# A change to a kernel

A Trainium2 kernel in raw Bass. Each change is traced through the code before it is run; then its result is given, and at the end why.

## The inputs

From the reference program:

~~~python
D_MODEL = 1024
BATCH = 1
SEQ = 256
DEPTH = 1
SSM_WIDTH = D_MODEL // 2
SSM_GROUP = 16
SSM_GROUPS = SSM_WIDTH // SSM_GROUP
SSM_STATE = 64
DT_MIN = 1e-3
DT_MAX = 1e-1
ATTN_HEADS = 8
HEAD_DIM = 64
ATTN_WIDTH = ATTN_HEADS * HEAD_DIM
MOBA_BLOCK = 256
MOBA_TOPK = 3
Q_CHUNK = 64
ROPE_THETA = 500000.0
ROT_DIM = HEAD_DIM // 4
IN_WIDTH = SSM_WIDTH + 3 * ATTN_WIDTH + 2 * D_MODEL
N_EXPERTS = 32
TOP_K = 4
D_FF = D_MODEL
SWIGLU_LIMIT = 7.0
SWIGLU_ALPHA = 1.702
EXPERT_ROWS = 256
RMS_EPS = 1e-5
kernel_name = 'hybrid_s5_moba_moe_block'
_drawn_inputs = setup_inputs
def setup_inputs(seed: int = 0) -> dict:
    key = jax.random.key(seed)
    ks = jax.random.split(key, 32)
    f32 = jnp.float32
    L, D, G, P, C = DEPTH, D_MODEL, SSM_GROUPS, SSM_STATE, SSM_GROUP
    def nrm(k, shape, scale):
        return jax.random.normal(k, shape, f32) * scale
    u01 = jax.random.uniform(ks[8], (L, G), f32)
    return {
        'x': nrm(ks[0], (BATCH, SEQ, D), 1.0),
        'c': nrm(ks[1], (BATCH, D), 1.0),
        'w_ada': nrm(ks[2], (L, D, 6 * D), D ** -0.5),
        'b_ada': nrm(ks[3], (L, 6 * D), 0.01),
        'g_mix': 1.0 + nrm(ks[4], (L, D), 0.01),
        'w_in': nrm(ks[5], (L, D, IN_WIDTH), D ** -0.5),
        'ssm_a_re': -0.5 + nrm(ks[6], (L, G, P), 0.01),
        'ssm_a_im': math.pi * jnp.arange(P, dtype=f32) + nrm(ks[7], (L, G, P), 0.01),
        'ssm_log_dt': math.log(DT_MIN) + u01 * (math.log(DT_MAX) - math.log(DT_MIN)),
        'ssm_b_re': nrm(ks[9], (L, G, P, C), (2 * C) ** -0.5),
        'ssm_b_im': nrm(ks[10], (L, G, P, C), (2 * C) ** -0.5),
        'ssm_c_re': nrm(ks[11], (L, G, C, P), (2 * P) ** -0.5),
        'ssm_c_im': nrm(ks[12], (L, G, C, P), (2 * P) ** -0.5),
        'ssm_d': nrm(ks[13], (L, SSM_WIDTH), 1.0),
        'w_glu': nrm(ks[14], (L, SSM_WIDTH, 2 * D), SSM_WIDTH ** -0.5),
        'w_attn_o': nrm(ks[15], (L, ATTN_WIDTH, D), ATTN_WIDTH ** -0.5),
        'w_out': nrm(ks[16], (L, D, D), D ** -0.5),
        'g_ffn': 1.0 + nrm(ks[17], (L, D), 0.01),
        'w_router': nrm(ks[18], (L, D, N_EXPERTS), D ** -0.5),
        'b_router': nrm(ks[19], (L, N_EXPERTS), 0.01),
        'w_gu': nrm(ks[20], (L, N_EXPERTS, D, 2 * D_FF), D ** -0.5),
        'b_gu': nrm(ks[21], (L, N_EXPERTS, 2 * D_FF), 0.01),
        'w_down': nrm(ks[22], (L, N_EXPERTS, D_FF, D), D_FF ** -0.5),
        'b_down': nrm(ks[23], (L, N_EXPERTS, D), 0.01),
        'g_final': 1.0 + nrm(ks[24], (D,), 0.01),
    }
def setup_inputs(seed=0):
    import zlib
    import numpy as np
    out = dict(_drawn_inputs(seed))
    spreads = {}
    factors = {'g_mix': 6.193,
     'ssm_a_re': 64.0,
     'ssm_log_dt': 20.947,
     'ssm_b_re': 22.472,
     'ssm_b_im': 32.195,
     'ssm_c_re': 25.152,
     'ssm_c_im': 22.018,
     'b_gu': 40.565,
     'b_down': 56.534,
     'g_final': 33.396,
     'ssm_a_im': 5.989,
     'g_ffn': 6.719,
     'b_router': 6.316}
    for name, (base, spread) in spreads.items():
        noise = np.random.default_rng([zlib.crc32(name.encode()), seed]).standard_normal(out[name].shape)
        drawn = base * np.exp(spread * noise) if base else spread * noise
        out[name] = jnp.asarray(drawn.astype(out[name].dtype))
    for name, factor in factors.items():
        out[name] = (out[name] * factor).astype(out[name].dtype)
    return out
~~~

## The kernel

This version passes the check below. Parts that the changes do not touch are left out, as marked.

~~~python
from contextlib import ExitStack
import numpy as np
import concourse.bass as bass
from concourse import mybir
F32 = mybir.dt.float32
I32 = mybir.dt.int32
ALU = mybir.AluOpType
ACT = mybir.ActivationFunctionType
AX = mybir.AxisListType
P = 128
D = 1024
T = 256
TT = T // P
KD = D // P
W = D // 2
# ... lines 16 to 20 left out
CAP = 64
# ... lines 22 to 37 left out
RUN = 4
# ... lines 39 to 68 left out
def build(nc, x, c, w_ada, b_ada, g_mix, w_in, a_re, a_im, log_dt, b_re, b_im, c_re, c_im, ssm_d,
          w_glu, w_attn_o, w_out, g_ffn, w_router, b_router, w_gu, b_gu, w_down, b_down, g_final,
# ... lines 71 to 74 left out
    def sem(name):
        return ctx.enter_context(nc.semaphore(name))
    ring = sb("ring", [P, SLOTS, SLOT])
    x_tok = sb("x_tok", [P, TT, D])
    xn_tok = sb("xn_tok", [P, TT, D])
    hT = sb("hT", [P, KD, T])
    cst = sb("cst", [P, C_ALL])
    ones = sb("ones", [P, P])
# ... lines 83 to 87 left out
    condb = sb("condb", [P, KD, 32])
# ... lines 89 to 91 left out
    at = [0]
# ... lines 93 to 101 left out
    v_tok = cut(TT * W).rearrange("p (i n) -> p i n", i=TT)
# ... lines 103 to 106 left out
    gaT = xn_tok[:, :, :].rearrange("p i d -> p (i d)").rearrange("p (m t) -> p m t", m=KD)
# ... lines 108 to 110 left out
    gate_mix, gate_ffn = gates[:, 0:D], gates[:, D:D + D // 2]
# ... lines 112 to 122 left out
    mx = sb("mx", [P, 2, 8])
    identb, maskb = (condb[:, :, :].rearrange("p k n -> p (k n)").bitcast(BF16)[:, P * j:P * j + P] for j in range(2))
# ... lines 125 to 139 left out
    def stored(k):
        return slice(P * (2 * (k % RUN) + k // RUN), P * (2 * (k % RUN) + k // RUN) + P)
# ... lines 142 to 161 left out
    late = hT.rearrange("p k t -> p (k t)")
    gate, up, sig, act_ = (late[:, 512 * j:512 * j + 512] for j in range(4))
    squares = tmp.rearrange("p r n -> p (r n)")
    actT = tmp[:, 0, :].rearrange("p (j h s) -> p j h s", j=4, h=2)
    ysb = tmp[:, 1, :]
    pick = ptmp[:, 0:TT * CAP // 2].bitcast(BF16).rearrange("p (i s) -> p i s", i=TT)
# ... lines 168 to 174 stand in the diff
    wr = probs[:, 0:256].rearrange("p (k e) -> p k e", k=KD)
    rt = probs[:, 256:640].rearrange("p (j i e) -> p j i e", j=6, i=TT)
    lg = probs[:, 640:704].rearrange("p (i e) -> p i e", i=TT)
    brt = probs[:, 704:736]
    shift_row = lg[0:1, 0, :]
    top = probs[:, 736:752].rearrange("p (i n) -> p i n", i=TT)
# ... lines 181 to 184 left out
    slotI = sb("slotI", [P, COLS])
    itab = sb("itab", [1, 48], I32)
    icnt = sb("icnt", [1, 2], I32)
    ps = ctx.enter_context(nc.psum_tensor("ps", [P, 8, 512], F32))
    gfin = [ps[:, b, :] for b in (2, 4)]
    arrived = [sem(f"arrived{s}") for s in range(SLOTS)]
# ... lines 191 to 197 stand in the diff
        Cblk1_set BT_up CT0_up CT1_up BT_sb CT0_sb CT1_sb phases modrow_sb modT_up mod1_sb sq1 xn1 xT_up
        hD_sb hA_sb proj_sb bu_up scanned xs_set xs_read rot_up rot_read rope_set sc_up negmax expd probs
        probsT_up probsT_sb o_up o_sb mod2_sb row_up row_sb y_skip gelu sig_ga sig_gb sigb_set ya_set
        yb_used merged out_up x1 sq2 xn2 x2T_up h2_sb logit_up top_set ex_set sel_set pos_up pos_sb pos_half rT_up
        rT_sb extra_set cum_up hot_set item_up item_sb hotb_set pick_set hg_up hg_sb gated sig_set
        act_set y_sb pw_up pw_sb pwT_set actT_up actT_sb comb_up comb_add sq3 fin_out
        curve_set angle_set pick_half hg_half up_c gate_s xh_set xr_set xm_set rstd_set
        x_split scale1_set turn turned row_max sqsum2 lnD lnA lnP
        cond_half ada_used Bsum_set mask_set phase_hi scale2_set hgl_up hgl_sb sums_set""".split()
    S = {n: sem(n) for n in names}
# ... lines 208 to 214 left out
    def square(eng, link, n, own):
        a, b = ecos[:, own, n // 2:n // 2 + 1], esin[:, own, n // 2:n // 2 + 1]
        c1, s1 = ecos[:, own, n + 1:n + 2], esin[:, own, n + 1:n + 2]
        link(eng.tensor_tensor(c1, a, a, ALU.mult))
        link(eng.tensor_tensor(s1, b, b, ALU.mult))
        link(eng.tensor_tensor(ecos[:, own, n:n + 1], c1, s1, ALU.subtract))
        link(eng.tensor_tensor(c1, a, b, ALU.mult))
        link(eng.tensor_tensor(esin[:, own, n:n + 1], c1, c1, ALU.add))
    def double(eng, link, n, own, scratch):
        w = min(ST // 2, 512 // n)
        for s in range(own.start, own.stop, w):
# ... lines 226 to 235 left out
    LOW, HIGH = slice(0, ST // 2), slice(ST // 2, ST)
    def first_phase(eng, link, own):
        link(eng.memset(ecos[:, own, 0:1], 1.0))
        link(eng.memset(esin[:, own, 0:1], 0.0))
        link(eng.tensor_copy(ecos[:, own, 1:2], sprm[:, 1, own].unsqueeze(2)))
        link(eng.tensor_copy(esin[:, own, 1:2], sprm[:, 2, own].unsqueeze(2)))
# ... lines 242 to 246 left out
    order = several("first", 0, 1, 2, 3) + several("in", 0, 2) + several("first", 4, 5, 6, 7) + several("in", 1, *range(3, 15))
# ... lines 248 to 251 left out
    use_order = several("first", 0, 1, 2, 3) + several("in", 0) + several("first", 4, 5, 6, 7) + several("in", 2, 1, *range(3, 16))
    use_order += several("ao", 0, 1) + several("glu", 0, 1, 2, 3) + several("out", 0, 1, 2, 3)
    done = {o: n + 1 for n, o in enumerate(use_order)}
    USED = len(use_order)
    def source(kind, n):
        if kind == "first":
            half, sc, k4 = n // 4, n % 4 // 2, n % 2
            return ada[:, 4 * k4:4 * k4 + 4, D * sc + W * half:D * sc + W * half + W]
        if kind == "ada":
            return ada[:, n % KD:n % KD + 1, 2 * D * (1 + n // KD):2 * D * (2 + n // KD)]
        if kind == "in":
            return win[:, 4 * (n % 2):4 * (n % 2) + 4, W * (n // 2):W * (n // 2) + W]
        if kind == "ao":
            return wao[:, :, W * n:W * n + W]
        if kind == "glu":
            j = (0, 2, 1, 3)[n]
            return glu[:, :, W * j:W * j + W]
        return wo[:, 2 * n:2 * n + 2, :]
    PROJ_BANK = (0, 2, 0, 2, 0, 0, 0, 4)
    ROT_BANK = (2, 0)
    MOD_BANK = {1: 6, 2: 2}
    LAST_BANK = (6, 0)
    GU_PIECES, DN_PIECES = 4, 2
# ... lines 275 to 280 stand in the diff
        return ring[:, at_slot(n), :]
    def four(n):
        return ring[:, n:n + 4, :].rearrange("p s n -> p (s n)")
    gu_slots = [mixer_at, four(0), phases_at, four(8)]
    dn_slots = [four(4)[:, 2 * SLOT * j:2 * SLOT * j + 2 * SLOT] for j in range(2)]
    def gu_slot(par, j):
        return gu_slots[2 * par + j // 2].rearrange("p (k n) -> p k n", k=RUN)[:, 2 * (j % 2):2 * (j % 2) + 2, :]
# ... lines 288 to 291 left out
    with nc.Block() as block:
        @block.sync
        def _(sp):
            sp.dma_start(rows[R_C:R_C + KD, :], c.rearrange("a (k p) -> (a k) p", p=P)).then_inc(S["rows_in"], 16)
            sp.dma_start(ident, const[:, C_ID:C_ID + P]).then_inc(S["rows_in"], 16)
            sp.dma_start(x_tok[:, :, :], x[0].rearrange("(i p) d -> p i d", p=P)).then_inc(S["x_in"], 16)
            def wait_free(n):
                if n >= SLOTS:
                    kind, number = order[n - SLOTS]
                    if kind == "ada":
                        sp.wait_ge(S["ada_used"], number + 1)
                    else:
                        sp.wait_ge(w_used, done[kind, number])
            def load_piece(n):
# ... lines 306 to 308 left out
                sp.dma_start(slot(n, src.shape[1]), src).then_inc(arrived[n % SLOTS], 16)
            def gu_rows(e):
                return w_gu[0, bass.ds(e, 1)].rearrange("e (a p b) n -> p (e a) b n", p=P, b=RUN)
            def dn_rows(e):
                return w_down[0, bass.ds(e, 1)].rearrange("e (h p q) n -> p (e h) q n", h=2, p=P)
            def load_gu(e, par, a):
                sp.dma_start(gu_slots[2 * par + a].rearrange("p (k n) -> p k n", k=RUN), gu_rows(e)[:, a]).then_inc(gu_in[GU_PIECES * par + 2 * a], 16)
            def fine_gu(e, par, j):
                b = 2 * (j % 2)
                sp.dma_start(gu_slot(par, j), gu_rows(e)[:, j // 2, b:b + 2]).then_inc(gu_in[GU_PIECES * par + j], 16)
            def load_dn(e, j):
                sp.dma_start(dn_slot(j), dn_rows(e)[:, j]).then_inc(dn_in[j], 16)
            def gu_row(e, par, j, b, s):
                k = 2 * (j % 2) + b
                sp.dma_start(gu_slot(par, j)[:, b:b + 1, :], gu_rows(e)[:, j // 2, k:k + 1]).then_inc(s, 16)
            def dn_two(e, j, b, s):
                sp.dma_start(dn_slot(j)[:, 2 * b:2 * b + 2, :], dn_rows(e)[:, j, 2 * b:2 * b + 2]).then_inc(s, 16)
            def half_gu(e, j, b):
                gu_row(e, e, j, b, gu_in[GU_PIECES * e + j])
            def half_dn(j, b):
                dn_two(0, j, b, dn_in[j])
            for n in range(place["in", 3] + 1):
                load_piece(n)
            sp.dma_start(cst[:, P:], const[:, P:]).then_inc(S["const_in"], 16)
            for r, (b, cc) in enumerate(((b_re, c_re), (b_im, c_im))):
                sp.dma_start(b_in[:, r], b[0].rearrange("(s q) p c -> (q p) s c", q=2)).then_inc(S["const_in"], 16)
                sp.dma_start(c_in[:, r], cc[0].rearrange("(m g) c p -> (g c) m p", m=KW)).then_inc(S["const_in"], 16)
            for n in range(place["in", 3] + 1, place["glu", 0]):
                load_piece(n)
            sp.wait_ge(S["sc_up"], HEADS // 2)
# ... lines 339 to 341 left out
            sp.wait_ge(S["xs_read"], KW)
# ... lines 343 to 345 left out
            sp.wait_ge(w_used, done["ao", 1])
# ... lines 347 to 352 left out
            for j in range(4):
                wait_free(PRE + 4 + j)
                half_dn(j // 2, j % 2)
            sp.wait_ge(S["merged"], 2)
            half_gu(1, 0, 0), half_gu(1, 0, 1), half_gu(1, 1, 1)
            for j in range(4):
# ... lines 359 to 364 stand in the diff
                    load_gu(e, par, a)
            def next_dn(i, e, part=range(DN_PIECES)):
                for j in part:
                    sp.wait_ge(w_used, i * PASS + (USED - PASS + GU_PIECES + j + 1))
                    load_dn(e, j)
            def next_fine_gu(e, par, part=range(GU_PIECES)):
# ... lines 371 to 381 stand in the diff
                next_gu(2 * q + 1, 2 * q + 1, 1)
                next_dn(2 * q, 2 * q)
            with sp.Fori(AHEAD, HALF_AHEAD) as q:
                next_gu(2 * q, 2 * q, 0, (0,))
                next_dn(2 * q - 1, 2 * q - 1)
                next_gu(2 * q, 2 * q, 0, (1,))
                next_gu(2 * q + 1, 2 * q + 1, 1, (0,))
                next_dn(2 * q, 2 * q)
                next_gu(2 * q + 1, 2 * q + 1, 1, (1,))
            with sp.Fori(HALF_AHEAD, COARSE // 2) as q:
                next_dn(2 * q - 1, 2 * q - 1)
                next_gu(2 * q, 2 * q, 0)
                next_dn(2 * q, 2 * q)
                next_gu(2 * q + 1, 2 * q + 1, 1)
            next_dn(COARSE - 1, COARSE - 1)
            next_gu(COARSE, COARSE, 0)
            next_dn(COARSE, COARSE)
            for e in range(COARSE + 1, EXPERTS - 1):
                next_fine_gu(e, e % 2)
                next_dn(e, e)
            z = EXPERTS - 1
            next_fine_gu(z, 1, (0, 1, 2))
            sp.wait_ge(w_used, z * PASS + (USED - 2 * PASS + GU_PIECES))
            gu_row(z, 1, 3, 0, gu_in[GU_PIECES + 3]), gu_row(z, 1, 3, 1, last_gu_in)
            next_dn(z, z, (0,))
            sp.wait_ge(w_used, z * PASS + (USED - PASS + GU_PIECES + DN_PIECES))
            dn_two(z, 1, 0, dn_in[1]), dn_two(z, 1, 1, last_dn_in)
            sp.wait_ge(S["item_sb"], 5)
            count = sp.value_load(icnt[0:1, 0:1], min_val=EXPERTS, max_val=ITEMS)
            with sp.If(count > EXPERTS):
                with sp.Fori(EXPERTS // 2, (ITEMS + 1) // 2) as q:
                    for par in range(2):
                        with sp.If(2 * q + par < count):
                            e = sp.value_load(itab[0:1, bass.ds(2 * q + par, 1)], min_val=0, max_val=EXPERTS - 1)
                            next_gu(2 * q + par, e, par)
                            next_dn(2 * q + par, e)
            for i, h in ((0, 0), (0, 1), (1, 0)):
                own = slice(W * h, W * h + W)
                sp.wait_ge(S["fin_out"], 2 * i + h + 1)
                sp.dma_start(out[0, P * i:P * i + P, own], x_tok[:, i, own]).then_inc(S["out_stored"], 16)
            sp.wait_ge(S["out_stored"], 32 * TT)
        @block.tensor
        def _(pe):
            mm = nc.tensor.matmul
# ... lines 426 to 432 left out
            def first_products(a):
                half, sc, k4 = a // 4, a % 4 // 2, a % 2
                w = slot(take("first", a), 4)
                for kk in range(4):
                    k = 4 * k4 + kk
                    for j in range(4):
                        last = mm(ps[32 * j:32 * j + 32, 5 + half, P * sc:P * sc + P], condb[:, k, :], w[:, kk, P * j:P * j + P],
                                  start=(k == 0), stop=(k == KD - 1), skip_group_check=True)
                last.then_inc(w_used, 1)
# ... lines 442 to 446 left out
            def x_columns(half):
                for k in range(4 * half, 4 * half + 4):
                    for i in range(TT):
                        last = nc.tensor.transpose(xT_bank(k)[:, P * i:P * i + P], xn_tok[:, i, P * k:P * k + P], ident)
# ... lines 451 to 469 left out
            def proj(g, h, part=(0, 1, 2, 3), ms=(0, 1, 2, 3)):
# ... lines 471 to 500 left out
                if part[-1] == 3 and ms[-1] == 3:
                    last.then_inc(w_used, 1)
# ... lines 503 to 552 left out
            def scores(p):
# ... lines 554 to 559 left out
                for c0, t0, s1 in ((0, 0, P), (P, P, T)):
                    for h in range(2):
                        a = HD * h
                        mm(ps[:, HEAD_BANK[h], c0:c0 + s1], qT[a:a + HD, p, t0:t0 + P], kT[a:a + HD, p, 0:s1], start=(c0 == 0), stop=False,
                           skip_group_check=True)
# ... lines 565 to 633 left out
            def gate_row(n):
                pe.wait_ge(S["mod2_sb"], n + 1)
                for k in range(KD):
                    t = (GT1, GT2)[n] + k
                    rows, bank = (slice(0, P), 6 + k // 4) if n == 0 else (slice(CAP * (k // 4), CAP * (k // 4) + CAP), 7)
                    own = ps[rows, bank, :].rearrange("p (n b) -> p b n", b=RUN)[:, k % RUN]
                    last = mm(own, mod[:, t:t + 1].to_broadcast([P, rows.stop - rows.start]), ident, start=True, stop=True, skip_group_check=True)
                last.then_inc(S["row_up"], 1)
            for n in range(2):
# ... lines 643 to 652 left out
                last.then_inc(w_used, 1)
# ... lines 654 to 656 left out
            for n, b in enumerate((4, 6, 0, 2)):
# ... lines 658 to 670 left out
                last.then_inc(w_used, 1)
# ... lines 672 to 676 left out
            def gate_up_biases():
                for h in range(2):
                    for b in range(2):
                        own = slice(EXPERTS * b, EXPERTS * b + EXPERTS)
# ... lines 681 to 700 left out
            def router_shift_rows():
                pe.wait_ge(shift_set, 1)
                mm(ps[:, 3, 2 * EXPERTS:3 * EXPERTS], ones[0:1, :], shift_row, start=True, stop=True,
                   skip_group_check=True).then_inc(S["logit_up"], 1)
# ... lines 705 to 729 left out
            for h in range(2):
                for n in range(4):
                    if (h, n) == (0, 2):
                        pe.wait_ge(S["x1"], 1)
# ... lines 734 to 739 left out
                    if (h, n) == (1, 2):
# ... lines 741 to 743 left out
                        position_sums(ones, 0, 1, True, False).then_inc(S["pos_up"], 1)
                    if (h, n) == (1, 3):
                        pe.wait_ge(S["x1"], 2)
                        router_columns(1, range(4))
                    w = slot(place["out", n], 2)
                    for kk in range(2):
                        k = 2 * n + kk
                        last = mm(ps[:, 6 + h, :], mergedT[:, k, P:T], w[:, kk, 512 * h:512 * h + 512],
                                  start=(k == 0), stop=(k == KD - 1))
                    if h == 1:
                        last.then_inc(w_used, 1)
# ... lines 755 to 757 left out
            pe.wait_ge(S["x_split"], 1)
            for f in range(KD):
                for c in range(3):
                    mm(ps[:, 2 + f // 4, CAP * (f % 4):CAP * (f % 4) + CAP], xpart[:, c, 0, stored(f)], pick[:, 0, :],
                       start=(f % 4 == 0 and c == 0), stop=False, skip_group_check=True)
            pe.wait_ge(S["h2_sb"], 2)
            router(1, range(4))
            pe.wait_ge(S["x1"], 3)
# ... lines 766 to 778 left out
            for f in range(KD):
                last = mm(ps[:, 2 + f // 4, CAP * (f % 4):CAP * (f % 4) + CAP], xn_tok[:, 1, stored(f)], pick32,
                          start=False, stop=True, skip_group_check=True)
                if f % 4 == 3:
                    last.then_inc(S["hgl_up" if f == 3 else "hg_up"], 1)
            def expert_counts():
                for i in range(TT):
                    for a in range(0, P, EXPERTS):
                        last = mm(ps[a:a + EXPERTS, 6, 0:1], sel[:, i, :], ones[:, 0:1],
                                  start=(i == 0), stop=(i == TT - 1), skip_group_check=True)
                last.then_inc(S["pos_up"], 1)
            def gather():
                for f in range(KD):
                    for i in range(TT):
                        for c in range(3):
                            last = mm(ps[:, 2, CAP * f:CAP * f + CAP], xpart[:, c, i, stored(f)], pick[:, i, :],
                                      start=(i == 0 and c == 0), stop=(i == TT - 1 and c == 2), skip_group_check=True)
                last.then_inc(S["hg_up"], 1)
            def further_items():
                own = slice(3 * EXPERTS, P)
                pe.wait_ge(S["pos_sb"], 2)
                for j, src in enumerate((rt[:, 1], rt[:, 2])):
                    for i in range(TT):
                        last = mm(ps[own, 3, T * j + P * i:T * j + P * i + P], src[:, i, :], ident, start=True, stop=True,
                                  skip_group_check=True)
                last.then_inc(S["rT_up"], 1)
                pe.wait_ge(S["extra_set"], 1)
                for a in range(0, P, EXPERTS):
                    mm(ps[a:a + EXPERTS, 6, 1:2], cst[0:EXPERTS, C_TRI32:C_TRI32 + EXPERTS], chunk[0:EXPERTS, 3:4], start=True,
                       stop=True, skip_group_check=True)
                mm(ps[0:1, 6, 2:3], ones[0:EXPERTS, 0:1], chunk[0:EXPERTS, 3:4], start=True, stop=True,
                   skip_group_check=True).then_inc(S["cum_up"], 1)
            def item_table():
                own = slice(3 * EXPERTS, P)
                pe.wait_ge(S["hot_set"], 1)
                for i in range(TT):
                    for a in (0, CAP):
                        t = P * i + a
                        mm(ps[a:a + CAP, 4, 16 * i:16 * i + OVER], rowT[:, 0, t:t + CAP], hot[own, 0, EXPERTS:ITEMS], start=True, stop=False,
                           skip_group_check=True)
                        mm(ps[a:a + CAP, 4, 16 * i:16 * i + OVER], ones[own, 0:CAP], hot[own, 1, EXPERTS:ITEMS], start=False, stop=True,
                           skip_group_check=True)
                mm(ps[:, 4, 2 * CAP:2 * CAP + OVER], ones[own, :], hot[own, 1, EXPERTS:ITEMS], start=True, stop=True, skip_group_check=True)
                mm(ps[0:1, 6, 8:8 + ITEMS], cst[:, C_E:C_E + 1], hot[:, 0, 0:ITEMS], start=True, stop=True,
                   skip_group_check=True).then_inc(S["item_up"], 1)
            def positions(i, first):
                if first:
# ... lines 826 to 828 left out
                for h in range(2):
                    last = mm(ps[CAP * h:CAP * h + CAP, 5, :], hotb[3 * EXPERTS:P, :], brow[3 * EXPERTS:P, 0:2 * T],
                              start=True, stop=True, skip_group_check=True)
                last.then_inc(S["pw_up"], 1)
            def combine(i, t):
                if t == 0:
                    pe.wait_ge(S["y_sb"], i)
                    pe.wait_ge(S["pwT_set"], i)
                for h in range(2):
                    pe.wait_ge(S["comb_add"], i * 4 + max(2 * t + h - 1, 0))
# ... lines 839 to 849 stand in the diff
                    pe.wait_ge(S["hotb_set"], i + 1)
                    gate_up_biases()
                    pe.wait_ge(S["hg_sb"], i + 1)
                for j in range(GU_PIECES):
                    if first and j == 1:
                        expert_counts()
                    if first and j == 2:
                        pe.wait_ge(S["hg_sb"], 1)
                    if first and j == 3:
                        further_items()
                    pe.wait_ge(gu_in[GU_PIECES * par + j], odd if j % 2 else turn * 16 + 16)
                    w = gu_slot(par, j)
                    for kk in range(2):
                        if last_expert and j == GU_PIECES - 1 and kk == 1:
                            pe.wait_ge(last_gu_in, 16)
                        for b in range(2):
                            for h in range(2):
                                last = mm(ps[CAP * h:CAP * h + CAP, b, :], hg[:, 2 * j + kk, :],
                                          w[:, kk, D * b + 512 * h:D * b + 512 * h + 512],
                                          start=False, stop=(j == GU_PIECES - 1 and kk == 1), skip_group_check=True)
                    last.then_inc(w_used, 1)
                    if j == 1 and not first:
                        combine(i, 0)
                if not first:
                    combine(i, 1)
                if last_expert:
                    spread_final()
                else:
                    pe.wait_ge(S["pick_set"], i + 2)
                    if first:
                        pe.wait_ge(S["x_split"], TT)
                    gather()
                if first:
# ... lines 883 to 885 left out
                own = slice(2 * EXPERTS, 3 * EXPERTS)
                for h in range(2):
                    last = mm(ps[CAP * h:CAP * h + CAP, 3, :], hotb[own, :], brow[own, 512 * h:512 * h + 512],
                              start=True, stop=False, skip_group_check=True)
                if first:
                    last.then_inc(S["comb_up"], 2 * TT)
                positions(i, first)
# ... lines 893 to 895 left out
                    last = nc.tensor.transpose(ps[:, j // 2, P * (j % 2):P * (j % 2) + P], act_[:, P * j:P * j + P], ident)
                    if j % 2 == 1:
                        last.then_inc(S["actT_up"], 1)
                for j in range(DN_PIECES):
                    pe.wait_ge(dn_in[j], i * 16 + 32)
                    w = dn_slot(j)
# ... lines 902 to 919 stand in the diff
            pe.wait_ge(S["item_sb"], 5)
            count = pe.value_load(icnt[0:1, 0:1], min_val=EXPERTS, max_val=ITEMS)
            for e in range(COARSE + 1, EXPERTS):
                item(e, e % 2, (e + 1) // 2 + 1 - e % 2, last_expert=(e == EXPERTS - 1), odd=FINE_GU + 16 * ((e - COARSE + 1) // 2))
            with pe.If(count > EXPERTS):
                pe.wait_ge(S["pick_set"], EXPERTS + 1)
                gather()
                with pe.Fori(EXPERTS // 2, (ITEMS + 1) // 2) as q:
                    for par in range(2):
                        with pe.If(2 * q + par < count):
                            item(2 * q + par, par, q + 1)
# ... lines 931 to 935 left out
            for t in range(TT):
                for h in range(2):
                    half = slice(CAP * h, CAP * h + CAP)
                    mm(ps[:, LAST_BANK[t] + h, :], pickwT[half, P * t:P * t + P], ysb[half, :], start=True, stop=True).then_inc(S["comb_up"], 1)
        @block.scalar
        def _(act):
# ... lines 942 to 946 left out
            act.dma_start(rows[R_ADA:R_ADA + 2 * KD, :], ada_bias[0:2 * D].rearrange("(k p) -> k p", p=P)).then_inc(more_rows_in, 16)
            act.dma_start(wide_rows[0:8, :], ada_bias[2 * D:6 * D].rearrange("(k p) -> k p", p=RUN * P)).then_inc(more_rows_in, 16)
# ... lines 949 to 962 left out
            for i in range(TT):
                link(nc.scalar.activation(hT[:, 4 * i:4 * i + 4, :].rearrange("p k t -> p (k t)"), x_tok[:, i, :], ACT.Square,
                                          accum_out=stat[:, 0, i:i + 1]))
            nc.scalar.activation(stat[:, 1, :], stat[:, 0, :], ACT.Sqrt, bias=stat[:, 3, 0:1], scale=1.0 / D).then_inc(S["sq1"], 1)
            def first_row_copy(half):
                act.wait_ge(w_used, done["first", 4 * half + 3])
# ... lines 969 to 981 left out
            def projected(g, dst):
                b = PROJ_BANK[g]
                act.wait_ge(w_used, done["in", 2 * g + 1])
                nc.scalar.copy(dst, ps[:, b:b + 2, :].rearrange("p b (m t) -> p (b m) t", t=dst.shape[2])).then_inc(S["proj_sb"], 1)
            def head_pair(p):
                act.wait_ge(S["negmax"], p + 1)
                for h in range(2):
                    for j, (a, b) in enumerate(((0, P), (P, 3 * P))):
                        c = 2 * j + h
                        nc.scalar.activation(prob[:, h, a:b], ps[:, 2 + h, a:b], ACT.Exp, bias=mx[:, p % 2, c:c + 1],
                                             scale=HD ** -0.5, accum_out=mx[:, p % 2, 4 + c:5 + c]).then_inc(S["expd"], 1)
                act.wait_ge(S["sums_set"], p + 1)
                for h in range(2):
                    for j, (a, b) in enumerate(((0, P), (P, 3 * P))):
                        c = 4 + 2 * j + h
                        nc.scalar.activation(prob[:, h, a:b], prob[:, h, a:b], ACT.Copy, scale=mx[:, p % 2, c:c + 1]).then_inc(S["probs"], 1)
# ... lines 998 to 1031 left out
            for j in range(2):
                act.dma_start(brow[EXPERTS * j:EXPERTS * j + EXPERTS, :], b_gu[0, :, D * j:D * j + D]).then_inc(S["late_in"], 16)
# ... lines 1034 to 1044 left out
            def sigmoid_b(h):
                act.wait_ge(w_used, done["glu", 2 * h + 1])
# ... lines 1047 to 1053 left out
            nc.scalar.copy(gate_mix, ps[:, 6:8, :].rearrange("p b n -> p (b n)")).then_inc(S["row_sb"], 1)
            sigmoid_b(1)
            row_copy(2)
            act.wait_ge(S["x1"], 1)
            nc.scalar.activation(squares, x_tok[:, 0, :], ACT.Square, accum_out=stat[:, 0, 0:1]).then_inc(S["sqsum2"], 1)
            act.wait_ge(S["sqsum2"], 1)
            nc.scalar.activation(stat[:, 1, 0:1], stat[:, 0, 0:1], ACT.Sqrt, bias=stat[:, 3, 0:1], scale=1.0 / D).then_inc(S["sq2"], 1)
# ... lines 1061 to 1063 left out
            nc.scalar.activation(halves(xpart[:, 0, 0]), odd_last(x_tok[:, 0, :]), ACT.Copy, scale=stat[:, 2, 0:1]).then_inc(S["xh_set"], 1)
            act.wait_ge(S["xr_set"], 1)
            nc.scalar.copy(xpart[:, 1, 0], xn_tok[:, 0, :]).then_inc(S["xm_set"], 1)
            act.wait_ge(S["x1"], 2)
            nc.scalar.activation(squares[:, 0:512], x_tok[:, 1, 0:512], ACT.Square, accum_out=mx[:, 0, 0:1]).then_inc(S["sqsum2"], 1)
            act.wait_ge(S["sqsum2"], 2)
            nc.scalar.activation(mx[:, 0, 2:3], mx[:, 0, 0:1], ACT.Identity, bias=stat[:, 3, 0:1], scale=1.0 / D).then_inc(S["sqsum2"], 1)
            act.wait_ge(S["x2T_up"], 2)
            nc.scalar.copy(hT[:, 0:4, P:T], ps[:, 4, :].rearrange("p (k t) -> p k t", k=4)).then_inc(S["h2_sb"], 1)
            act.wait_ge(S["x1"], 3)
            nc.scalar.activation(squares[:, 512:1024], x_tok[:, 1, 512:1024], ACT.Square, accum_out=mx[:, 0, 1:2]).then_inc(S["sqsum2"], 1)
            act.wait_ge(S["x2T_up"], 3)
            nc.scalar.copy(hT[:, 4:6, P:T], ps[:, 1, 0:T].rearrange("p (k t) -> p k t", k=2)).then_inc(S["h2_sb"], 1)
            act.wait_ge(S["sqsum2"], 4)
            nc.scalar.activation(stat[:, 1, 1:2], mx[:, 0, 1:2], ACT.Sqrt, bias=mx[:, 0, 2:3], scale=1.0 / D).then_inc(S["sq2"], 1)
            act.wait_ge(S["rstd_set"], 2)
            nc.scalar.activation(halves(xn_tok[:, 1, :]), odd_last(x_tok[:, 1, :]), ACT.Copy, scale=stat[:, 2, 1:2]).then_inc(S["sq2"], 1)
            act.wait_ge(S["sq2"], 3)
            nc.scalar.copy(xpart[:, 0, 1], xn_tok[:, 1, :]).then_inc(S["xh_set"], 1)
            for i in range(TT):
                act.wait_ge(S["top_set"], i + 1)
                nc.scalar.activation(rt[:, 3, i, :], lg[:, i, :], ACT.Exp, bias=rs[:, i, 0:1]).then_inc(S["ex_set"], 1)
            act.wait_ge(S["xr_set"], 2)
            nc.scalar.copy(xpart[:, 1, 1], xn_tok[:, 1, :]).then_inc(S["xm_set"], 1)
# ... lines 1088 to 1095 stand in the diff
                    act.wait_ge(S["gated"], i * 2 + (g + 1))
                    nc.scalar.activation(sig[:, pair], gate[:, pair], ACT.Sigmoid, scale=ALPHA).then_inc(S["sig_set"], 1)
                for j in range(2):
                    act.wait_ge(S["actT_up"], i * 2 + (j + 1))
                    nc.scalar.copy(actT[:, 2 * j:2 * j + 2].rearrange("p j h s -> p (j h s)"),
                                   ps[:, j, 0:T]).then_inc(S["actT_sb"], 1)
                act.wait_ge(S["pw_up"], i + 1)
                if first:
                    act.wait_ge(S["x_split"], TT)
                else:
                    act.wait_ge(S["pwT_set"], i)
                nc.scalar.copy(poswt, ps[:, 5, :]).then_inc(S["pw_sb"], 1)
            item(0, first=True)
            act.wait_ge(S["row_up"], 4)
            nc.scalar.copy(gate_ffn, ps[:, 7, :]).then_inc(S["row_sb"], 1)
            with act.Fori(1, EXPERTS) as i:
                item(i)
            act.wait_ge(S["item_sb"], 5)
            count = act.value_load(icnt[0:1, 0:1], min_val=EXPERTS, max_val=ITEMS)
            with act.If(count > EXPERTS):
                with act.Fori(EXPERTS, ITEMS) as i:
                    with act.If(i < count):
                        item(i)
            nc.scalar.activation(stat[:, 1, :], stat[:, 3, :], ACT.Sqrt).then_inc(S["sq3"], 1)
# ... lines 1120 to 1127 stand in the diff
            act.wait_ge(last_out, 1)
            act.dma_start(out[0, P:T, W:D], x_tok[:, 1, W:D]).then_inc(S["out_stored"], 16)
        @block.gpsimd
        def _(pool):
            nc.gpsimd.memset(ones[:, :], 1.0).then_inc(S["ones_set"], 1)
            link = linker(pool, S["lnP"])
# ... lines 1134 to 1145 left out
            pool.wait_ge(w_used, done["first", 7])
# ... lines 1147 to 1165 left out
        def _(dve):
# ... lines 1167 to 1176 left out
            V.tensor_copy(condb[:, :, :], cond[:, :].unsqueeze(2).to_broadcast([P, KD, 32])).then_inc(S["cond_set"], 1)
# ... lines 1178 to 1188 left out
            def row(j):
# ... lines 1190 to 1192 left out
            V.tensor_tensor(two(row(5)), two(are[:, :]), dtb, ALU.mult).then_inc(S["angle_set"], 1)
            link(V.tensor_tensor(two(row(6)), two(aim[:, :]), dtb, ALU.mult))
            link(V.tensor_scalar(row(8), row(6), 1.0 / TWO_PI, ROUND, ALU.mult, ALU.add))
            link(V.tensor_scalar(row(8), row(8), -ROUND, None, ALU.add))
# ... lines 1197 to 1200 left out
            for part in parts + [rest]:
                link(V.scalar_tensor_tensor(row(6), row(8), -float(part), row(6), ALU.mult, ALU.add))
            V.tensor_scalar(row(6), row(6), float(np.float32(3.1415925)), -float(np.float32(3.1415925)), ALU.min, ALU.max).then_inc(S["angle_set"], 1)
            dve.wait_ge(S["curve_set"], 4)
            link(V.tensor_tensor(row(1), row(7), row(7), ALU.mult))
            link(V.tensor_scalar(row(1), row(1), -2.0, 1.0, ALU.mult, ALU.add))
            link(V.tensor_tensor(row(8), row(0), row(1), ALU.mult))
            link(V.tensor_tensor(row(9), row(0), row(2), ALU.mult))
            link(V.tensor_scalar(row(8), row(8), -1.0, None, ALU.add))
            link(V.tensor_tensor(row(10), are[:, :], are[:, :], ALU.mult))
            link(V.tensor_tensor(row(11), aim[:, :], aim[:, :], ALU.mult))
            link(V.tensor_tensor(row(10), row(10), row(11), ALU.add))
            link(V.reciprocal(row(10), row(10)))
            dve.wait_ge(S["sq1"], 1)
            link(V.reciprocal(stat[:, 2, :], stat[:, 1, :]))
            for i in range(TT):
                V.tensor_scalar(xn_tok[:, i, :], x_tok[:, i, :], stat[:, 2, i:i + 1], None, ALU.mult).then_inc(S["xn1"], 1)
            link(V.tensor_tensor(row(11), row(8), are[:, :], ALU.mult))
            link(V.tensor_tensor(row(12), row(9), aim[:, :], ALU.mult))
            link(V.tensor_tensor(row(11), row(11), row(12), ALU.add))
            link(V.tensor_tensor(row(3), row(11), row(10), ALU.mult))
            dve.wait_ge(more_cols_up, 1)
            V.tensor_copy(cols[:, KD:R_ALL], ps[:, 0, KD:R_ALL]).then_inc(S["cols_sb"], 1)
            link(V.tensor_tensor(row(11), row(9), are[:, :], ALU.mult))
            link(V.tensor_tensor(row(12), row(8), aim[:, :], ALU.mult))
            link(V.tensor_tensor(row(11), row(11), row(12), ALU.subtract))
            V.tensor_tensor(row(4), row(11), row(10), ALU.mult).then_inc(S["ssm_rows"], 1)
# ... lines 1228 to 1265 left out
            def rotary(n):
# ... lines 1267 to 1269 left out
                for b in range(2):
                    t = tmp[:, b, :].rearrange("p (m t) -> p m t", m=2)
                    own = dst[:, 2 * b:2 * b + 2, :]
# ... lines 1273 to 1284 left out
            def recurrence(j):
# ... lines 1286 to 1297 left out
                V.tensor_tensor(t0, br, cs, ALU.mult).then_inc(S["turn"], 1)
                V.tensor_tensor(t1, bi, cs, ALU.mult).then_inc(S["turn"], 1)
                dve.wait_ge(S["turn"], 4 * j + 2)
                V.tensor_tensor(br, br, sn, ALU.mult).then_inc(S["turn"], 1)
                V.tensor_tensor(bi, bi, sn, ALU.mult).then_inc(S["turn"], 1)
                dve.wait_ge(S["turn"], 4 * j + 4)
# ... lines 1304 to 1312 left out
            def largest(p):
                b = p % 2
                dve.wait_ge(S["sc_up"], p + 1)
                V.tensor_reduce(mx[:, b, 0:2], ps[:, 2:4, 0:P], AX.X, ALU.max).then_inc(S["row_max"], 1)
                V.tensor_reduce(mx[:, b, 2:4], ps[:, 2:4, P:3 * P], AX.X, ALU.max).then_inc(S["row_max"], 1)
                dve.wait_ge(S["row_max"], 2 * p + 2)
                V.tensor_scalar(mx[:, b, 0:4], mx[:, b, 0:4], -HD ** -0.5, None, ALU.mult).then_inc(S["negmax"], 1)
            def inverse_sums(p):
                b = p % 2
                dve.wait_ge(S["expd"], 4 * p + 4)
                V.reciprocal(mx[:, b, 4:8], mx[:, b, 4:8]).then_inc(S["sums_set"], 1)
# ... lines 1324 to 1335 left out
            def ada_part(a):
# ... lines 1337 to 1341 left out
                elif a == KD:
                    dve.wait_ge(w_used, done["in", 15])
# ... lines 1344 to 1362 left out
            def attended(h):
                dve.wait_ge(S["sig_gb"], 1)
                dve.wait_ge(w_used, done["ao", h])
# ... lines 1366 to 1399 left out
            def add_rows_of(i, n, width, banks):
# ... lines 1401 to 1403 left out
                V.tensor_tensor(x_tok[:, i, part], x_tok[:, i, part], scr, ALU.add).then_inc(S["x1"], 1)
# ... lines 1405 to 1428 left out
            def expert_of(i):
                V.tensor_copy(hotb, hot[:, 0, bass.ds(i, 1)].to_broadcast([P, CAP])).then_inc(S["hotb_set"], 1)
# ... lines 1431 to 1449 left out
            V.tensor_tensor(xpart[:, 2, 0], xn_tok[:, 0, :], xpart[:, 1, 0], ALU.subtract).then_inc(S["x_split"], 1)
            dve.wait_ge(w_used, USED)
# ... lines 1452 to 1461 left out
            def first_modulated(half):
                f4 = slice(4 * half, 4 * half + 4)
                dve.wait_ge(S["hg_up" if half else "hgl_up"], 1)
                V.tensor_tensor(hg[:, f4, :], ps[:, 2 + half, 0:T].rearrange("p (f s) -> p f s", f=4),
                                scale2[:, f4].unsqueeze(2).to_broadcast([P, 4, CAP]), ALU.mult).then_inc(S["hg_half" if half else "turn"], 1)
                if half:
                    dve.wait_ge(S["hg_half"], 1)
                else:
                    dve.wait_ge(S["turn"], 4 * 2 * KW + 1)
# ... lines 1471 to 1475 left out
            V.tensor_tensor(xn_tok[:, 1, :], xn_tok[:, 1, :], xpart[:, 0, 1], ALU.subtract).then_inc(S["xr_set"], 1)
# ... lines 1477 to 1490 left out
            V.tensor_tensor(xpart[:, 2, 1], xn_tok[:, 1, :], xpart[:, 1, 1], ALU.subtract).then_inc(S["x_split"], 1)
            def modulated(done):
                dve.wait_ge(S["hg_up"], done)
                V.tensor_tensor(hg, ps[:, 2, :].rearrange("p (f s) -> p f s", f=KD),
                                scale2[:, :].unsqueeze(2).to_broadcast([P, KD, CAP]), ALU.mult).then_inc(S["hg_half"], 1)
                dve.wait_ge(S["hg_half"], done)
                V.tensor_tensor(hg, hg, mod[:, SH2:SH2 + KD].unsqueeze(2).to_broadcast([P, KD, CAP]), ALU.add).then_inc(S["hg_sb"], 1)
# ... lines 1498 to 1501 left out
            V.tensor_scalar(chunk[:, 3:4], chunk[:, 0:1], float(3 * CAP), chunk[:, 2:3], ALU.is_gt, ALU.add).then_inc(S["extra_set"], 1)
# ... lines 1503 to 1512 left out
            V.scalar_tensor_tensor(base, base, -float(CAP), oh, ALU.mult, ALU.mult).then_inc(S["hot_set"], 1)
# ... lines 1514 to 1517 left out
            def scaled_rows(i):
                dve.wait_ge(w_used, i * PASS + USED)
# ... lines 1520 to 1525 left out
            def item(i, first=False, last_expert=False):
                dve.wait_ge(S["hg_up"], i + 1)
                choose(i + 1)
                if not first:
                    weights_of(i - 1, i)
                    scaled_rows(i)
                    dve.wait_ge(S["comb_add"], i * 4)
                    add_rows(i, 0)
                dve.wait_ge(w_used, i * PASS + (USED + GU_PIECES))
                pair = [slice(2 * P * g, 2 * P * g + 2 * P) for g in range(2)]
                for g in range(2):
                    V.tensor_scalar(rows_of(gate[:, pair[g]]), down_pair(ps[:, 0, :], g), LIMIT, None, ALU.min).then_inc(S["gated"], 1)
                for g in range(2):
                    V.tensor_scalar(rows_of(up[:, pair[g]]), down_pair(ps[:, 1, :], g), LIMIT, -LIMIT, ALU.min, ALU.max).then_inc(S["up_c"], 1)
                    dve.wait_ge(S["sig_set"], i * 2 + (g + 1))
                    V.tensor_tensor(gate[:, pair[g]], gate[:, pair[g]], sig[:, pair[g]], ALU.mult).then_inc(S["gate_s"], 1)
                    dve.wait_ge(S["gate_s"], i * 2 + (g + 1))
                    dve.wait_ge(S["up_c"], i * 2 + (g + 1))
                    V.scalar_tensor_tensor(act_[:, pair[g]], up[:, pair[g]], 1.0, gate[:, pair[g]], ALU.add, ALU.mult).then_inc(S["act_set"], 1)
                if first:
                    dve.engine_nop().then_inc(S["comb_add"], 2 * TT)
                else:
                    add_rows(i, 1)
                if not last_expert:
                    modulated(i + 2)
                dve.wait_ge(S["actT_up"], i * 2 + 2)
                expert_of(i + 1)
# ... lines 1553 to 1556 left out
            V.tensor_scalar(slotI[:, EXPERTS:ITEMS], ps[:, 4, 2 * CAP:2 * CAP + OVER], -1.0, cst[:, C_SL:C_SL + 1], ALU.mult, ALU.add).then_inc(S["item_sb"], 1)
# ... lines 1558 to 1575 left out
            V.tensor_tensor(ysb, x_tok[:, 1, W:D], gfin[1], ALU.mult).then_inc(last_scaled, 1)
            dve.wait_ge(S["sq3"], 2)
            link(V.reciprocal(stat[:, 2, 0:1], stat[:, 1, 0:1]))
            for h in range(2):
                own = slice(W * h, W * h + W)
                V.scalar_tensor_tensor(x_tok[:, 0, own], x_tok[:, 0, own], stat[:, 2, 0:1], gfin[h], ALU.mult, ALU.mult).then_inc(S["fin_out"], 1)
# ... lines 1582 to 1584 left out
            V.scalar_tensor_tensor(x_tok[:, 1, 0:W], x_tok[:, 1, 0:W], stat[:, 2, 1:2], gfin[0], ALU.mult, ALU.mult).then_inc(S["fin_out"], 1)
# ... lines 1586 to 1600 left out
~~~

## The check

Each version is built for the chip and then run in the instruction-level simulator with its race detector on. The run must end, and the outputs must be finite and agree with the reference within bounds. A version can fail by a data race, a semaphore race, a deadlock, NaN or inf, wrong values, a read of memory that it has not written, or a refusal by the build. The simulator fills memory that was never written with NaN and refuses most reads of bytes that still belong to an earlier tile. The race detector takes semaphore waits and drains, with what follows from them, as order. Queue order serves between TensorE's matmuls and transposes, except in the row-tile case below; on another engine it does not order a compute instruction's write after an earlier compute instruction's read, whatever the distance. It also counts as data races, when nothing orders them, two engines on one PSUM bank and 32-partition quadrant, reads included; two matmuls from different row tiles of one tiling mode into one bank and quadrant; and two Pool instructions in which different Q7 cores both read or both write the same 16 partitions, the cores being counted from each operand's start partition. A wait on an engine's compute instruction covers its earlier compute instructions. Most reads of SBUF or PSUM bytes last written under another tensor's name are refused, padding included.

## Change 1, to the kernel above

~~~diff
--- before.py
+++ after.py
@@ -168,7 +168,8 @@
     hotb = ptmp[:, CAP:2 * CAP]
     pick32 = ptmp[:, 2 * CAP:3 * CAP]
     wr2 = ptmp[:, 256:512].rearrange("p (k e) -> p k e", k=KD)
-    gfin_row = [xn_tok[32 * h:32 * h + 1, 0, 0:W] for h in range(2)]
+    gfin_row = [a[32 * h:32 * h + 1, :] for h in range(2) for a in (xn_tok[:, 1, 3 * T:4 * T], condb[:, :, :].rearrange("p k n -> p (k n)"))]
+    early_rows = [gate_mix, xn_tok[:, 0, :]]
     poswt, pickwT = xn_tok[:, 1, 0:2 * T], xn_tok[:, 1, 2 * T:3 * T]
     brow = cst[:, C_COS:C_COS + D]
     rowT = brow[3 * EXPERTS:P, 0:2 * T].rearrange("p (j t) -> p j t", j=2)
@@ -191,7 +192,7 @@
     gu_in = [sem(f"gu_in{s}") for s in range(2 * 4)]
     dn_in = [sem(f"dn_in{s}") for s in range(2)]
     w_used = sem("w_used")
-    last_gu_in, last_dn_in, x_sums = sem("last_gu_in"), sem("last_dn_in"), sem("x_sums")
+    last_gu_in, last_dn_in, early_dn_in = sem("last_gu_in"), sem("last_dn_in"), sem("early_dn_in")
     last_scaled, last_out = sem("last_scaled"), sem("last_out")
     more_rows_in, more_cols_up, shift_set = sem("more_rows_in"), sem("more_cols_up"), sem("shift_set")
     names = """x_in const_in rows_in ssm_in late_in gfin_in out_stored ones_set cols_up cols_sb cond_set ssm_rows sprm_up sprm_sb Bblk_set Cblk0_set
@@ -275,6 +276,7 @@
     PASS = GU_PIECES + DN_PIECES
     FINE, AHEAD, HALF_AHEAD, COARSE = 5, 6, 10, 28
     FINE_GU = 16 * 4
+    EARLY = 4
     def at_slot(n):
         return (n - PRE) % SLOTS
     def held(n):
@@ -359,6 +361,10 @@
                 wait_free(PRE + 8 + j)
                 half_gu(1, 2 + j // 2, j % 2)
             half_gu(1, 1, 0)
+            sp.wait_ge(S["x1"], 3)
+            sp.wait_ge(S["x_split"], 1)
+            for b in range(2):
+                sp.dma_start(early_rows[b], dn_rows(EARLY)[:, 1, 2 + b]).then_inc(early_dn_in, 16)
             def next_gu(i, e, par, part=(0, 1)):
                 for a in part:
                     sp.wait_ge(w_used, i * PASS + (USED - 2 * PASS + 2 * a + 2))
@@ -371,11 +377,14 @@
                 for j in part:
                     sp.wait_ge(w_used, e * PASS + (USED - 2 * PASS + j + 1))
                     fine_gu(e, par, j)
-            with sp.Fori(1, FINE // 2 + 1) as q:
-                next_fine_gu(2 * q, 0)
-                next_dn(2 * q - 1, 2 * q - 1)
-                next_fine_gu(2 * q + 1, 1)
-                next_dn(2 * q, 2 * q)
+            for e in range(1, FINE):
+                next_fine_gu(e + 1, (e + 1) % 2)
+                if e == EARLY:
+                    next_dn(e, e, (0,))
+                    sp.wait_ge(w_used, e * PASS + (USED - PASS + GU_PIECES + DN_PIECES))
+                    dn_two(e, 1, 0, dn_in[1])
+                else:
+                    next_dn(e, e)
             with sp.Fori(FINE // 2 + 1, AHEAD) as q:
                 next_gu(2 * q, 2 * q, 0)
                 next_dn(2 * q - 1, 2 * q - 1)
@@ -839,11 +848,11 @@
                     half = slice(CAP * h, CAP * h + CAP)
                     mm(ps[:, 6 + h, :], pickwT[half, P * t:P * t + P], ysb[half, :], start=True, stop=True).then_inc(S["comb_up"], 1)
             def spread_final():
-                pe.wait_ge(S["gfin_in"], 32)
-                for h in range(2):
-                    own = slice(32 * h, 32 * h + 1)
-                    mm(gfin[h], ones[own, :], gfin_row[h], start=True, stop=True)
-            def item(i, par, turn, first=False, last_expert=False, odd=FINE_GU):
+                pe.wait_ge(S["gfin_in"], 64)
+                for r in range(4):
+                    own = slice(32 * (r // 2), 32 * (r // 2) + 1)
+                    mm(gfin[r // 2][:, T * (r % 2):T * (r % 2) + T], ones[own, :], gfin_row[r], start=True, stop=True, skip_group_check=True)
+            def item(i, par, turn, first=False, last_expert=False, odd=FINE_GU, early=False):
                 if first:
                     pe.wait_ge(S["hgl_sb"], 1)
                 else:
@@ -902,18 +911,21 @@
                     for q in range(4):
                         if last_expert and j == DN_PIECES - 1 and q == 2:
                             pe.wait_ge(last_dn_in, 16)
+                        if early and j == DN_PIECES - 1 and q == 2:
+                            pe.wait_ge(early_dn_in, 32)
+                        row = early_rows[q - 2] if early and j == DN_PIECES - 1 and q >= 2 else w[:, q]
                         if j == 0 and q % 2 == 0:
                             pe.wait_ge(S["actT_sb"], i * 2 + (q // 2 + 1))
                         for h in range(2):
-                            last = mm(ps[CAP * h:CAP * h + CAP, 3, :], actT[:, q, j, :], w[:, q, 512 * h:512 * h + 512],
+                            last = mm(ps[CAP * h:CAP * h + CAP, 3, :], actT[:, q, j, :], row[:, 512 * h:512 * h + 512],
                                       start=False, stop=(j == DN_PIECES - 1 and q == 3), skip_group_check=True)
                     last.then_inc(w_used, 1)
             item(0, 0, 1, first=True, odd=32)
             gate_row(1)
             item_table()
-            with pe.Fori(0, FINE // 2) as q:
+            for q in range(FINE // 2):
                 item(2 * q + 1, 1, q + 1, odd=q * 16 + 32)
-                item(2 * q + 2, 0, q + 2, odd=q * 16 + 48)
+                item(2 * q + 2, 0, q + 2, odd=q * 16 + 48, early=(2 * q + 2 == EARLY))
             with pe.Fori(FINE // 2, COARSE // 2) as q:
                 item(2 * q + 1, 1, q + 1)
                 item(2 * q + 2, 0, q + 2)
@@ -1088,8 +1100,8 @@
             act.wait_ge(S["rT_up"], 1)
             nc.scalar.copy(brow[3 * EXPERTS:P, 0:2 * T], ps[3 * EXPERTS:P, 3, :]).then_inc(S["rT_sb"], 1)
             act.wait_ge(S["x_split"], TT)
-            for h in range(2):
-                act.dma_start(gfin_row[h], g_final[W * h:W * h + W].rearrange("(a d) -> a d", a=1)).then_inc(S["gfin_in"], 16)
+            for r in range(4):
+                act.dma_start(gfin_row[r], g_final[T * r:T * r + T].rearrange("(a d) -> a d", a=1)).then_inc(S["gfin_in"], 16)
             def item(i, first=False):
                 for g in range(2):
                     pair = slice(2 * P * g, 2 * P * g + 2 * P)
@@ -1120,8 +1132,8 @@
             act.wait_ge(S["sq3"], 1)
             for i in range(TT):
                 act.wait_ge(S["comb_add"], count * 4 + (2 * i + 2))
-                nc.scalar.activation(late[:, D * i:D * i + D], x_tok[:, i, :], ACT.Square, accum_out=mx[:, i, 0:1]).then_inc(x_sums, 1)
-                act.wait_ge(x_sums, i + 1)
+                nc.scalar.activation(late[:, D * i:D * i + D], x_tok[:, i, :], ACT.Square, accum_out=mx[:, i, 0:1]).then_inc(S["sqsum2"], 1)
+                act.wait_ge(S["sqsum2"], 4 + i + 1)
                 nc.scalar.activation(stat[:, 1, i:i + 1], mx[:, i, 0:1], ACT.Sqrt, bias=stat[:, 3, 0:1], scale=1.0 / D).then_inc(S["sq3"], 1)
             act.wait_ge(last_scaled, 2)
             nc.scalar.activation(x_tok[:, 1, W:D], ysb, ACT.Copy, scale=stat[:, 2, 1:2]).then_inc(last_out, 1)
~~~

### Trace

1. The hunks, in order.
- H1: `gfin_row` becomes four rows of 256 in `xn_tok[:, 1, 768:1024]` and flat `condb`, on partitions 0 and 32. New `early_rows = [gate_mix, xn_tok[:, 0, :]]`.
- H2: semaphore `x_sums` is replaced by `early_dn_in`; the count is unchanged.
- H3: `EARLY = 4`.
- H4: SP waits `x1` 3 and `x_split` 1, then issues two DMAs of `dn_rows(4)[:, 1, 2 + b]` into `early_rows[b]`.
- H5: the first SP `Fori` becomes a Python loop; expert 4 loads only rows 0:2 of `dn_slot(1)`.
- H6: `spread_final` waits `gfin_in` 64 and issues four matmuls into banks 2 and 4; `item` gains `early`.
- H7: item 4 waits `early_dn_in` 32 and reads `early_rows` for j=1, q=2,3; the first PE `Fori` is unrolled.
- H8: four ACT DMAs into `gfin_row[r]`.
- H9: the final squares count on `sqsum2`.

2. H5, order and thresholds. `USED` = 8 first + 16 in + 2 ao + 4 glu + 4 out = 34, `PASS` = 6. The old loop, q=1,2, issued gu2, dn1, gu3, dn2, gu4, dn3, gu5, dn4. The new loop, e=1..4, issues gu(e+1), dn(e): the same sequence, with parity `(e + 1) % 2` = 0,1,0,1. For e=4, j=0 waits 24+34-6+4+1 = 57. The replaced j=1 wait was 58; the new one is 24+(34-6+4+2) = 58. Item 3's last down matmul raises `w_used` to 34+4·6 = 58, so `dn_slot(1)` is free when `dn_two(4, 1, 0, ...)` writes it.

3. H5/H7, `dn_in`. PE waits `dn_in[j] >= i * 16 + 32`. On `dn_in[1]`, item 0 gets two `half_dn` (32), items 1 to 3 add 16 each (80), and `dn_two(4, 1, 0, dn_in[1])` adds 16, giving 96 = 4·16+32. Item 5 expects 112 and its `load_dn` supplies it. Can 96 be met by a later DMA? Item 5's j=1 load waits `w_used` 64, after item 4 ends, so it cannot.

4. H7, what item 4 reads. j=0: `w[:, q]`, q=0..3, fully loaded. j=1, q=0,1: rows 0:2 of `dn_slot(1)`, loaded by `dn_two` from rows 0:2. q=2,3: `early_rows[0]` and `[1]`, holding `dn_rows(4)[:, 1, 2]` and `[:, 1, 3]`, each [128, 1024], sliced `[:, 512 * h:512 * h + 512]`. These are the rows the whole load would have put at `w[:, 2]` and `w[:, 3]`. The stale rows 2:4 of the slot are skipped, and item 5's load overwrites them after wait 64. `pe.wait_ge(early_dn_in, 32)` is the full sum of the only two increments. `early` is true only at q=1, where 2q+2 = 4; `odd` stays 32, 48, 48, 64.

5. H4, write into `xn_tok[:, 0, :]`. Does an earlier reader remain unordered? The printed last readers are ACT `copy(xpart[:, 1, 0], xn_tok[:, 0, :])` (`xm_set` 1) and DVE `tensor_tensor(xpart[:, 2, 0], xn_tok[:, 0, :], xpart[:, 1, 0], ...)` (`x_split` 1). The DVE instruction consumes the ACT copy's output; its wait is in lines 1431 to 1449, left out, but the read after write was already ordered in a race-free version. SP's wait on `x_split` 1 therefore covers both, and earlier DVE uses of the `gaT` view. PE's first gather reads `xpart` for tile 0, not `xn_tok[:, 0]`. The former tenant, `gfin_row`, has moved out, so no second DMA lands there.

6. H4, write into `gate_mix`. ACT writes it with `copy(gate_mix, ps[:, 6:8, :]...)`. The highest printed wait on `x1` is 3, after which ACT squares the last half, `x_tok[:, 1, 512:1024]`; that increment ends `add_rows_of` on DVE, and a wait on it covers DVE's earlier instructions. The lines that read `gate_mix` and define `gates` are left out. `gate_ffn` is columns 1024:1536, disjoint from 0:1024, so ACT's later `copy(gate_ffn, ...)` does not meet the DMA.

7. H4, can the new SP waits close a cycle? They stand after the mixer pieces and the loads of experts 0 and 1. `x1` 3 and `x_split` 1 come before item 0 on DVE; what SP issues afterwards concerns experts 2 and up and waits `w_used` 35 or more. Nothing that produces those two counts needs a later SP load.

8. H1/H8, placement. The list runs h outer, a inner: r=0 `xn_tok` partition 0, r=1 `condb` partition 0, r=2 `xn_tok` partition 32, r=3 `condb` partition 32. Flat `condb` is 8·32 = 256 = T wide. `poswt` holds 0:512 and `pickwT` 512:768 of `xn_tok[:, 1]`, leaving 768:1024 untouched in the item loop. Among the earlier readers of those columns: PE's matmuls on `xn_tok[:, 1, stored(f)]`, ACT's `copy(xpart[:, 1, 1], ...)`, DVE's `x_split` 2 instruction. The DMAs follow `act.wait_ge(S["rT_up"], 1)`, raised in `further_items` inside item 0, later on PE than those matmuls, and `act.wait_ge(S["x_split"], TT)`, whose instruction consumes the ACT copy. All three are covered.

9. `condb` also carries `identb` and `maskb` in its first 512 bytes, which r=1 and r=3 overwrite on partitions 0 and 32. PE's reads in `first_products` precede `rT_up`. No printed line of the expert phase names `identb` or `maskb`; the transposes there use `ident`. Their readers are left out.

10. H6, the matmuls. r=0,1 use `ones[0:1, :]` into bank 2 columns 0:256 and 256:512; r=2,3 use `ones[32:33, :]` into bank 4. Both operands start on the same partition, and `g_final[256r:256r+256]` lands at column 256r of the pair. Two row tiles in one bank? Row tile 0 writes only bank 2 and row tile 32 only bank 4. The second `start=True` in a bank: the Trainium skill, PSUM — Partial Sum Buffer, states that it clears the bank's written bits and leaves the data readable; it warns of lost partial sums only where a group still accumulates, and each matmul here is complete alone. `gfin_in` reaches 4·16 = 64, the full count. Bytes are written and read under the same tensor names.

11. H9. ACT raises `sqsum2` four times earlier: tile 0 square (1), first half square (2), Identity (3), second half square (4), and waits 4. The final squares make 5 and 6; the waits are 4+0+1 = 5 and 4+1+1 = 6. Each wait sits between the `accum_out` write of `mx[:, i, 0:1]` and the `Sqrt` that reads it, with only that square able to meet it. No printed use of `x_sums` remains.

12. Build. No new SBUF or PSUM tensor, no extra semaphore. The unrolled loops pass plain integers to `bass.ds` and the waits, forms that `dn_two(0, ...)` and the loop over experts 29 to 31 take as well. All new DMAs are float32 DRAM to SBUF with contiguous rows, on SP or ACT.

13. Weighing. Counts on `w_used`, `dn_in`, `gfin_in`, `early_dn_in` and `sqsum2` agree, and item 4 gets the same weights. The riskiest new access is the DMA into `gate_mix` and `xn_tok[:, 0, :]`, closed on the printed lines by `sp.wait_ge(S["x1"], 3)` and `sp.wait_ge(S["x_split"], 1)`. A residual race could come from an alias in omitted lines. The version should pass.

Verdict before the run: it passes the check (chance of passing: 85 in 100).

### Result

The version passed the check. It also gave the right result on a Trainium2 chip.

## Why change 1 passed

A near version failed with a data race:

~~~text
PsumBankConflict: PSUM bank conflict (core 0): PE WRITE(ps) and the earlier PE WRITE(ps) both use PSUM bank 2, partitions 0-31, and nothing orders them: the earlier instruction is PE instruction #4354 and engine PE is only synchronized with PE instructions through #4335. PSUM collision: two Tensor Engine matmuls from different row tiles (stationary operands at SBUF partitions 0 and 32, tiling mode 32x128) write the same PSUM bank quadrant (partitions 0-127 and 0-127) without ordering. The PE array runs different row tiles of one tiling mode concurrently; on trn2 this is NRT error 1004 (PSUM_COLLISION) at 4 or more fp32 columns per matmul and silently wrong sums at 1-2 columns.
[cut]
~~~

From that version to this one:

~~~diff
--- before.py
+++ after.py
@@ -169,5 +169,5 @@
     pick32 = ptmp[:, 2 * CAP:3 * CAP]
     wr2 = ptmp[:, 256:512].rearrange("p (k e) -> p k e", k=KD)
-    gfin_row = [xn_tok[32 * r:32 * r + 1, 1, 3 * T:4 * T] for r in range(4)]
+    gfin_row = [a[32 * h:32 * h + 1, :] for h in range(2) for a in (xn_tok[:, 1, 3 * T:4 * T], condb[:, :, :].rearrange("p k n -> p (k n)"))]
     early_rows = [gate_mix, xn_tok[:, 0, :]]
     poswt, pickwT = xn_tok[:, 1, 0:2 * T], xn_tok[:, 1, 2 * T:3 * T]
@@ -851,5 +851,5 @@
                 pe.wait_ge(S["gfin_in"], 64)
                 for r in range(4):
-                    own = slice(32 * r, 32 * r + 1)
+                    own = slice(32 * (r // 2), 32 * (r // 2) + 1)
                     mm(gfin[r // 2][:, T * (r % 2):T * (r % 2) + T], ones[own, :], gfin_row[r], start=True, stop=True, skip_group_check=True)
             def item(i, par, turn, first=False, last_expert=False, odd=FINE_GU, early=False):
~~~

The change most easily breaks in `spread_final`, where four one-row matmuls now fill two PSUM banks. The deciding rule is in the Trainium skill, PSUM — Partial Sum Buffer, and in the message alike: TensorE writes from different row tiles of one tiling mode into one bank and quadrant collide, and queue order does not separate them.

`gfin[r // 2]` sends r=0,1 to bank 2 and r=2,3 to bank 4. With `own = slice(32 * (r // 2), 32 * (r // 2) + 1)` the stationary operand `ones[own, :]` starts at partitions 0, 0, 32, 32, so each bank is written by one row tile. `gfin_row` matches: two rows per partition, one in `xn_tok[:, 1, 3 * T:4 * T]` and one in flat `condb`.

The near version had `own = slice(32 * r, 32 * r + 1)`, giving partitions 0, 32, 64, 96. Bank 2 then took r=0 from partition 0 and r=1 from partition 32, with no wait between them. The message reports bank 2, stationary operands at partitions 0 and 32, and tiling mode 32x128; it names no source lines, so #4354 is likely the r=0 matmul. Disjoint columns 0:256 and 256:512 did not help. Bank 4 would likely have collided too, from 64 and 96 (not shown, the message is cut).

The trace in hindsight. Step 10 decided it: it asked "Two row tiles in one bank?" and found row tile 0 on bank 2 alone and row tile 32 on bank 4 alone, the point where the near version failed. Step 13 ranked the DMAs into `early_rows` as the greater risk instead.

Step 7 is false in one detail: what SP issues after the new waits does not only concern experts 2 and up, because expert 1's down rows are loaded there too, by `next_dn(e, e)` at e=1. Those loads wait `w_used` 39 and 40, so its conclusion stands.

Steps 5, 6, 8 and 9 rested on left-out lines: the DVE waits before the `x_split` instructions, the readers of `gate_mix`, and the readers of `identb` and `maskb`. The pass settles these for the checker: no unordered access there was reported. It also settles step 12's assumption that the build takes plain integers in the unrolled loops. The chip result is a separate run and was right.

To carry over. When one matmul into a PSUM bank is split into several with few contraction rows, list for each bank the start partition of every stationary operand. Matmuls from different row tiles of one tiling mode that write the same quadrant need different banks, or a wait or an explicit drain between them, even at disjoint columns.
